# Hybrid layer of gated linear attention and sliding-window attention with normalisation

A Trainium2 kernel in Tile, and a series of changes to it. Each change is traced through the code, then its result is given.

The kernel walks the sequence in blocks of `TB = 512` tokens and streams the weights in the order that `weight_order` lists, through two-slot `wr`, `wh` and `wl` tags (the two parts of the last four weights take `"g"` slots). Each weight and each projection input is split into a rounded high part and a low remainder, and `proj` sums their products in PSUM with 24 matmuls per unit. Gates, convolutions, a chunked recurrent state `S` and a windowed softmax run on VectorE, ScalarE and GpSimd between the matmuls, with keys and values of the window passed through the DRAM tiles `kd` and `vd`. Background generators emit work after a given number of ticks, where a tick is one `yield` of the projection being filled. Tile adds the semaphores, and a tile takes its slot at its first write.

## The inputs

The reference program's inputs, by name, type and shape:

~~~text
x: float32 [1, 2048, 1024]
meta_tokens: float32 [16, 1024]
w_in: float32 [1, 1024, 8720]
b_gate: float32 [1, 2048]
conv_w: float32 [1, 4, 3072]
a_log: float32 [1, 8]
dt_bias: float32 [1, 8]
gdn_norm_w: float32 [1, 128]
sinks: float32 [1, 16]
w_proj_a: float32 [1, 1024, 1024]
w_proj_b: float32 [1, 1024, 1024]
w_out: float32 [1, 1024, 1024]
ln_w: float32 [1, 1024]
ln_b: float32 [1, 1024]
~~~

## The kernel

This version passes the check below. Parts that the changes do not touch are left out, as marked.

~~~python
import heapq
import math
from contextlib import ExitStack
import numpy as np
import concourse.bass as bass
import concourse.tile as tile
from concourse import mybir
from concourse._compat import with_exitstack
F32 = mybir.dt.float32
F32R = mybir.dt.float32r
BF16 = mybir.dt.bfloat16
I32 = mybir.dt.int32
AF = mybir.ActivationFunctionType
ALU = mybir.AluOpType
AX = mybir.AxisListType
P = 128
D = 1024
SEQ = 2048
TB = 512
NK = 8
NC4 = TB // P
NM = 16
NH = 8
KV = 4
ALPHA = 2.0 ** 0.25
LN_EPS = 1e-5
U_QA, U_KA, U_VA, U_ZA, U_QB, U_KB, U_ZB, U_GA, U_GB, U_PA, U_PB = 0, 8, 16, 24, 32, 40, 42, 50, 58, 66, 74
MAGIC = float(0x5F3759DF)
LO = 3
CONV = (2, 1, 1)
DMA = (1, 3, 4, 1, 2, 4)
COLS = 2
GS = (26, 9)
NG = 6
RATES = (0.50, 0.60, 0.50, 0.60, 1.20)
SIDE = (0.60, 0.50, 0.50, 0.55, 0.35)
def weight_order(nblk):
    fm = lambda *us: [("fm", u) for u in us]
    conv = lambda g: [base + 2 * g + i for base in (U_KA, U_QA, U_VA) for i in range(2)]
    z = lambda g: [U_ZA + 2 * g, U_ZA + 2 * g + 1]
    swa = lambda kv: [base + 2 * kv + i for base in (U_QB, U_ZB) for i in range(2)]
    r, pool = [], set()
    for b in range(nblk):
        r += [("tm", i) for i in range(3)] + fm(*conv(0), U_KB, U_KB + 1)
        for g in range(4):
            r += fm(*(conv(g + 1) if g < 3 else swa(0)), *z(g))
        n = len(r)
        for kv in range(1, KV):
            r += fm(*swa(kv))
        for v in range(NG):
            r += fm(U_GA + v, U_GB + v, U_PA + v)
        pool.update(range(n, len(r)))
        r += fm(*(U_PB + v for v in range(NG)))
        for v in range(NG, 8):
            r += fm(U_GA + v, U_GB + v, U_PA + v, U_PB + v)
        r += [("wo", i) for i in range(8)]
    return r, pool
@with_exitstack
def hybrid_kernel(
    ctx: ExitStack,
    tc: tile.TileContext,
    xT: bass.AP,
    xtok: bass.AP,
    xmT: bass.AP,
# ... lines 65 to 80 left out
    slope: bass.AP,
    out_: bass.AP,
):
    nc = tc.nc
    ctx.enter_context(tc.manual_schedule())
    V, A, G, T, SY = nc.vector, nc.scalar, nc.gpsimd, nc.tensor, nc.sync
    seq = xtok.shape[0]
    nblk = seq // TB
    cp = ctx.enter_context(tc.tile_pool(name="cp", bufs=1))
    wp = ctx.enter_context(tc.tile_pool(name="wp", bufs=2))
    xp = ctx.enter_context(tc.tile_pool(name="xp", bufs=8))
    gp = ctx.enter_context(tc.tile_pool(name="gp", bufs=GS[0]))
    sp = ctx.enter_context(tc.tile_pool(name="sp", bufs=GS[1]))
    tp = ctx.enter_context(tc.tile_pool(name="tp", bufs=2))
    pa = ctx.enter_context(tc.tile_pool(name="pa", bufs=4, space=bass.MemoryType.PSUM))
    pp = ctx.enter_context(tc.tile_pool(name="pp", bufs=4, space=bass.MemoryType.PSUM))
    dp = ctx.enter_context(tc.tile_pool(name="dp", bufs=1, space=bass.MemoryType.DRAM))
    dq = ctx.enter_context(tc.tile_pool(name="dq", bufs=4, space=bass.MemoryType.DRAM))
    cnt = [0]
    def nm(s):
        cnt[0] += 1
        return f"{s}_{cnt[0]}"
    def g4(shape, dt=F32):
        return gp.tile(shape, dt, tag="g", name=nm("g"))
    def y4(shape, dt=F32):
        return gp.tile(shape, dt, tag="g", name=nm("y"))
    def s2(shape, dt=F32):
        return sp.tile(shape, dt, tag="s", name=nm("s"))
    def tiny(shape, tag, bufs=None):
        if bufs is None:
            bufs = 1 if tag[0] == "m" and tag not in ("mn", "mv") or tag[:2] == "gm" and tag[-1] not in "eg" else 2
        return tp.tile(shape, F32, tag=tag, name=nm(tag), bufs=bufs)
    def bank(pool=None):
        if pool is None:
            return pp.tile([P, 512], F32, tag="ps", name=nm("ps"))
        return pool.tile([P, 512], F32, tag="acc", name=nm("acc"))
    f = lambda ap: ap.bitcast(F32)
    def split_lo(out_, src, hi, pool=False):
        eng = G if pool else V
        eng.tensor_tensor(out=out_, in0=src, in1=f(hi), op=ALU.subtract)
    S = [cp.tile([P, 2, P], F32, name=f"S{g}") for g in range(4)]
    carry = cp.tile([P, 24, 3], F32, name="carry")
    junk = cp.tile([P, P], F32, name="junk")
    kmt = cp.tile([P, 2, KV, NM], F32R, name="kmt")
    xm = cp.tile([P, NK, 32], F32R, name="xm")
    kd = dp.tile([2, 2 * P, seq], F32, name="kd")
    vd = dp.tile([NM + seq, KV, 2, 64], F32, name="vd")
    def rsqrt_small(dst, x, shp, tag):
        hx = tiny(shp, tag + "h")
        it = tp.tile(shp, I32, tag=tag + "i", name=nm(tag + "i"))
        t = tiny(shp, tag + "t")
        V.tensor_scalar(out=it, in0=x.bitcast(I32), scalar1=1, scalar2=None, op0=ALU.logical_shift_right)
        V.tensor_scalar(out=dst.bitcast(I32), in0=it, scalar1=-1.0, scalar2=MAGIC, op0=ALU.mult, op1=ALU.add)
        V.tensor_scalar(out=hx, in0=x, scalar1=-0.5, scalar2=None, op0=ALU.mult)
        for _ in range(3):
            V.tensor_tensor(out=t, in0=dst, in1=dst, op=ALU.mult)
            V.tensor_tensor(out=t, in0=t, in1=hx, op=ALU.mult)
            V.scalar_tensor_tensor(out=dst, in0=t, scalar=1.5, in1=dst, op0=ALU.add, op1=ALU.mult)
    wlist, on_pool = weight_order(nblk)
    raws, parts = {}, {}
    state = {"dma": 0, "split": 0, "use": 0, "more": 0}
    def w_src(key):
        if key[0] == "tm":
            n = 2 if key[1] == 2 else 3
            return wtm[:, 3 * key[1]:3 * key[1] + n, :], [P, n, 272]
        if key[0] == "wo":
            return wo[key[1] // 4, :, 2 * (key[1] % 4):2 * (key[1] % 4) + 2, :], [P, 2, 512]
        return wfm[key[1]], [P, NK, P]
    clock = {"now": 0, "n": 0}
    waiting = []
    def bg(gen, after=0):
        if after:
            clock["n"] += 1
            heapq.heappush(waiting, (clock["now"] + after, clock["n"], gen))
            return
        try:
            r = next(gen)
        except StopIteration:
            return
        if callable(r):
            def poll(r=r):
                while not r():
                    yield 3
                bg(gen)
            bg(poll())
            return
        bg(gen, r)
    def tick():
        clock["now"] += 1
        while waiting and waiting[0][0] <= clock["now"]:
            bg(heapq.heappop(waiting)[2])
    def until(cond):
        while not cond():
            yield
    def run(fill, streams=(), rates=()):
        due = [0.0] * len(streams)
        for g_ in fill:
            for _ in g_:
                tick()
                for i, s in enumerate(streams):
                    due[i] += rates[i]
                    if due[i] >= 1.0:
                        due[i] -= 1.0
                        next(s, None)
    def drain(gen):
        for _ in gen:
            tick()
    def series(*gens):
        for g_ in gens:
            yield from g_
    def next_dma():
        i = state["dma"]
        if i < len(wlist) and i < state["use"] + state["more"] + 2:
            src, shape = w_src(wlist[i])
            raw = wp.tile(shape, F32, tag="wr", name=nm("wr"))
            SY.dma_start(out=raw, in_=src)
            raws[i] = (raw, shape)
            state["dma"] += 1
    def next_split():
        i = state["split"]
        if i >= len(wlist) or i >= state["use"] + state["more"] + 1:
            return
        state["split"] += 1
        raw, shape = raws.pop(i)
        keep = i >= len(wlist) - 4
        hi = g4(shape, F32R) if keep else wp.tile(shape, F32R, tag="wh", name=nm("wh"))
        A.activation(hi, raw, AF.Copy)
        lo = g4(shape, F32R) if keep else wp.tile(shape, F32R, tag="wl", name=nm("wl"))
        parts[i] = (hi, lo, raw)
        if i in on_pool:
            split_lo(lo, raw, hi, True)
            return
        if i:
            yield LO
        split_lo(lo, raw, hi)
    def get_w(key, keep=False):
        i = state["use"]
        assert wlist[i] == key, (wlist[i], key)
        state["use"] += 1
        if not keep:
            next_dma()
        bg(next_split())
        hi, lo, raw = parts.pop(i)
        return (hi, lo, raw) if keep else (hi, lo)
    def proj(u, rh, rl, done, meta=None):
        wh, wl, raw = get_w(("fm", u), True) if meta is not None else (*get_w(("fm", u)), None)
        ps = bank(pa)
        n = 0
        for w_, rs in ((wh, (rh, rl)), (wl, (rh,))):
            for k, r_ in ((k, r_) for k in range(NK) for r_ in rs):
                T.matmul(ps, w_[:, k, :], r_(k), start=(n == 0), stop=(n == 3 * NK - 1))
                n += 1
                if meta is not None and n == 12:
                    pm = bank(pa)
                    for k_ in range(NK):
                        a = 32 * (k_ % 4)
                        T.matmul(pm[a:a + 32, :P], f(xm[:, k_, :]), raw[:, k_, :], start=k_ < 4, stop=k_ >= 4, tile_position=(0, a))
                    raw = None
                    next_dma()
                if n % 6 == 0 and n < 3 * NK:
                    yield
        def end():
            if meta is not None:
                ms = s2([P, P])
                A.activation(ms, pm[:, :P], AF.Copy)
                yield 3
                pf = pm[:, 256:256 + NM]
                T.matmul(pf, ms, i8, start=True, stop=True)
                meta(pf)
            yield from done(ps)
        bg(end())
        yield
    def gates_math(src, n, pr, res):
        shp = [pr, n, NH]
        sg = f"gm{n}"
        be = tiny(shp, sg + "be")
        V.tensor_scalar(out=be, in0=src[:, :, 0:8], scalar1=-80.0, scalar2=None, op0=ALU.max)
        u = tiny(shp, sg + "u")
        V.tensor_tensor(out=u, in0=src[:, :, 8:16], in1=dtt[:pr].unsqueeze(1).to_broadcast(shp), op=ALU.add)
        nu = tiny(shp, sg + "nu")
        V.scalar_tensor_tensor(out=nu, in0=u, scalar=-1.0, in1=u, op0=ALU.mult, op1=ALU.min)
        A.activation(be, be, AF.Exp, scale=-1.0)
        w = tiny(shp, sg + "w")
        A.activation(w, nu, AF.Exp)
        yield 6
        V.tensor_scalar(out=be, in0=be, scalar1=1.0, scalar2=None, op0=ALU.add)
        V.reciprocal(out=be, in_=be)
        t = tiny(shp, sg + "t")
        V.tensor_scalar(out=t, in0=w, scalar1=2.0, scalar2=None, op0=ALU.add)
        V.reciprocal(out=t, in_=t)
        V.tensor_tensor(out=t, in0=t, in1=w, op=ALU.mult)
        z = tiny(shp, sg + "z")
        V.tensor_tensor(out=z, in0=t, in1=t, op=ALU.mult)
        pl = tiny(shp, sg + "pl")
        V.tensor_scalar(out=pl, in0=z, scalar1=2.0 / 17, scalar2=2.0 / 15, op0=ALU.mult, op1=ALU.add)
        for c in (13, 11, 9, 7, 5, 3, 1):
            V.tensor_tensor(out=pl, in0=pl, in1=z, op=ALU.mult)
            V.tensor_scalar(out=pl, in0=pl, scalar1=2.0 / c, scalar2=None, op0=ALU.add)
        V.tensor_tensor(out=pl, in0=pl, in1=t, op=ALU.mult)
        V.scalar_tensor_tensor(out=pl, in0=u, scalar=0.0, in1=pl, op0=ALU.max, op1=ALU.add)
        gg = tiny(shp, sg + "g")
        V.tensor_tensor(out=gg, in0=pl, in1=expa[:pr].unsqueeze(1).to_broadcast(shp), op=ALU.mult)
        yield 3
        res["b"], res["g"] = be, gg
    meta = {}
    def meta_tok(psm):
        ms = s2([32, 272])
        V.tensor_copy(ms, psm[:32, :272])
# ... lines 289 to 292 left out
        pv = pf[:NM, :256].rearrange("p (k d) -> p k d", k=KV)
        A.activation(vm[:, :, 0, :], pv, AF.Copy)
        V.tensor_tensor(out=vm[:, :, 1, :], in0=pv, in1=f(vm[:, :, 0, :]), op=ALU.subtract)
        bm = tiny([NM, 1, 16], "bm")
        V.tensor_copy(bm[:, 0, :], pf[:NM, 256:272])
        yield 1
        SY.dma_start(out=vd[0:NM], in_=f(vm))
        r = {}
        yield from gates_math(bm, 1, NM, r)
        yield 2
        pe = bank()
        T.matmul(pe[:NM, :NH], strict[:NM, :NM], r["g"][:, 0, :], start=True, stop=True)
        es = cp.tile([NM, NH], F32, name="esm")
        A.activation(es, pe[:NM, :NH], AF.Exp)
        bk = cp.tile([NM, 2, NH], F32, name="bgm")
        V.tensor_copy(bk[:, 0, :], r["b"][:, 0, :])
        V.tensor_copy(bk[:, 1, :], r["g"][:, 0, :])
        meta["b"], meta["g"], meta["es"] = bk[:, 0, :], bk[:, 1, :], es
    def meta_kb(u):
        def go(pf):
            for i in range(2):
                kv = 2 * u + i
                src = pf[64 * i:64 * i + 64, :NM]
                A.activation(kmt[0:64, 0, kv, :], src, AF.Copy)
                A.activation(kmt[64:128, 0, kv, :], src, AF.Copy)
                for a in (0, 64):
                    V.tensor_tensor(out=kmt[a:a + 64, 1, kv, :], in0=src, in1=f(kmt[64 * i:64 * i + 64, 0, kv, :]), op=ALU.subtract)
        return go
    def meta_conv(g, mstage, kind):
        base = (U_KA, U_VA)[kind] + 2 * g
        acc = tiny([P, 2, NM], "macc")
        tmp = tiny([P, 2, NM], "mtmp")
        for tap in range(4):
            wv = cw[:, base:base + 2, tap].unsqueeze(2).to_broadcast([P, 2, NM])
            V.tensor_tensor(out=tmp if tap else acc, in0=mstage[:, 2 * kind:2 * kind + 2, tap:tap + NM], in1=wv, op=ALU.mult)
            if tap:
                V.tensor_tensor(out=acc, in0=acc, in1=tmp, op=ALU.add)
        yield 2
        th = tiny([P, 2, NM], "mth")
        A.activation(th, acc, AF.Tanh, scale=0.5)
        yield 2
        km = tiny([P, 2, NM], "mkm")
        V.scalar_tensor_tensor(out=km, in0=th, scalar=1.0, in1=acc, op0=ALU.add, op1=ALU.mult)
        yield 2
        pt = bank()
        for i in range(2):
            T.transpose(out=pt[:NM, i * P:i * P + P], in_=km[:, i, :], identity=ident)
        kt = g4([NM, 2, P])
        A.activation(kt, pt[:NM, 0:256].rearrange("p (h d) -> p h d", h=2), AF.Copy)
        return km, kt
    def meta_heads(g, mstage, ok):
        h0 = 2 * g
        yield lambda: ok("kT", 1) and "es" in meta
        km, kt = yield from meta_conv(g, mstage, 0)
        pk = bank()
# ... lines 348 to 350 left out
        G.tensor_tensor(
            out=gt,
            in0=tri[:NM, :NM].unsqueeze(1).to_broadcast([NM, 2, NM]),
            in1=meta["g"][:, h0:h0 + 2].unsqueeze(2).to_broadcast([NM, 2, NM]),
            op=ALU.mult,
        )
# ... lines 357 to 360 left out
        pe = bank()
        T.matmul(pe[:NM, :32], strict[:NM, :NM], gt, start=True, stop=False)
        T.matmul(pe[:NM, :32], identb, maskb.unsqueeze(1).to_broadcast([NM, 2, NM]), start=False, stop=True)
        E = tiny([NM, 32], "mE")
        A.activation(E, pe[:NM, :32], AF.Exp)
# ... lines 366 to 378 left out
        LT = tiny([NM, 2, NM], "mLT")
# ... lines 380 to 383 left out
        d1 = dq.tile([2, NM, NM], F32, tag="md1", name=nm("md1"))
# ... lines 385 to 391 left out
        for j in range(NM - 1):
            n, r = j + 1, NM - 1 - j
            V.tensor_tensor(out=tm[:, :n, :r], in0=X[:, :n, j:j + 1].to_broadcast([2, n, r]),
                            in1=L[:, j:j + 1, j + 1:].to_broadcast([2, n, r]), op=ALU.mult)
            V.tensor_tensor(out=X[:, :n, j + 1:], in0=X[:, :n, j + 1:], in1=tm[:, :n, :r], op=ALU.add)
            if j % 5 == 4:
                yield 2
        yield 1
        d2 = dq.tile([2, NM, NM], F32, tag="md2", name=nm("md2"))
        SY.dma_start(out=d2, in_=X)
        yield 3
        XT = tiny([NM, 2, NM], "mXT")
# ... lines 404 to 407 left out
        R = s2([NM, 2, P])
# ... lines 409 to 417 left out
        yield 2
        pS = bank()
        for hh in range(2):
            T.matmul(pS[:, hh * P:hh * P + P], kt[:, hh, :], wc[:, hh, :], start=True, stop=True)
        V.tensor_copy(S[g], pS[:, 0:256].rearrange("p (h d) -> p h d", h=2))
        meta["S", g] = True
    def load_x(b, q, dst, lag):
        xh, xl = dst
        raw = y4([P, 2, TB])
        SY.dma_start(out=raw, in_=xT[:, 2 * q:2 * q + 2, b * TB:(b + 1) * TB])
        if lag:
            yield lag
        h = xp.tile([P, 2, TB], F32R, tag="x", name=nm("xh"))
        A.activation(h, raw, AF.Copy)
        if lag:
            yield 2
        l = xp.tile([P, 2, TB], F32R, tag="x", name=nm("xl"))
        split_lo(l, raw, h)
        xh.append(h)
        xl.append(l)
    nextx = ([], [])
    for q in range(4):
        for _ in load_x(0, q, nextx, 0):
            pass
        if q < 2:
            next_dma()
        if q == 0:
            xmr = s2([P, NK, NM])
            SY.dma_start(out=xmr, in_=xmT)
            for _ in next_split():
                pass
        if q == 1:
            A.activation(xm[:, :, 0:NM], xmr, AF.Copy)
            V.tensor_tensor(out=xm[:, :, NM:32], in0=xmr, in1=f(xm[:, :, 0:NM]), op=ALU.subtract)
    cm = cp.tile([P, 3, P], F32, name="cm")
    SY.dma_start(out=cm, in_=cmat)
# ... lines 454 to 456 left out
    ones = cp.tile([P, P], F32, name="ones")
    V.memset(ones, 1.0)
    strictr = cp.tile([P, P], F32R, name="strictr")
    V.tensor_copy(strictr, strict)
    identb = cp.tile([NM, NM], BF16, name="identb")
    V.tensor_copy(identb, ident[:NM, :NM])
    maskb = cp.tile([NM, NM], BF16, name="maskb")
    V.tensor_scalar(out=maskb, in0=tri[:NM, :NM], scalar1=-1.0, scalar2=1e30, op0=ALU.add, op1=ALU.mult)
    i8 = cp.tile([P, NM], F32, name="i8")
    V.tensor_reduce(out=i8, in_=ident.rearrange("p (a m) -> p m a", m=NM), op=ALU.add, axis=AX.X)
    i2 = i8[0:32]
    cw = cp.tile([P, 24, 4], F32, name="cw")
    SY.dma_start(out=cw, in_=convw)
    expa = cp.tile([P, NH], F32, name="expa")
    SY.dma_start(out=expa, in_=alog.to_broadcast([P, NH]))
    A.activation(expa, expa, AF.Exp)
    V.tensor_scalar(out=expa, in0=expa, scalar1=-1.0, scalar2=None, op0=ALU.mult)
    dtt = cp.tile([P, NH], F32, name="dtt")
    SY.dma_start(out=dtt, in_=dtb.to_broadcast([P, NH]))
    gw = cp.tile([P, 1], F32, name="gw")
    SY.dma_start(out=gw, in_=gnw)
    snk = cp.tile([P, 8], F32, name="snk")
    SY.dma_start(out=snk, in_=sinks)
    nsnk = cp.tile([P, 8], F32, name="nsnk")
    V.tensor_scalar(out=nsnk, in0=snk, scalar1=-1.0, scalar2=None, op0=ALU.mult)
    bg_ = cp.tile([P, 16], F32, name="bg_")
    SY.dma_start(out=bg_, in_=bgate)
    V.tensor_scalar(out=bg_, in0=bg_, scalar1=0.5, scalar2=None, op0=ALU.mult)
    xi = cp.tile([P, 8, 32], F32, name="xi")
    SY.dma_start(out=xi, in_=xinit)
    md = cp.tile([P, NM], F32, name="md")
    SY.dma_start(out=md, in_=mdist)
    slp = cp.tile([P, 8], F32, name="slp")
    SY.dma_start(out=slp, in_=slope)
    def block(b, nextx):
        t0 = b * TB
        first, last = b == 0, b == nblk - 1
        xh, xl = nextx
        fxh = lambda k: xh[k // 2][:, k % 2, :]
        fxl = lambda k: xl[k // 2][:, k % 2, :]
        gates = {}
        def tokens():
            accs = [bank(pa) for _ in range(3)] + [bank()]
            psm = bank() if first else None
            for kq in range(3):
                wh, wl = get_w(("tm", kq))
                n = min(3, NK - 3 * kq)
                for lo in (False, True):
                    for k4 in range(n):
                        k = 3 * kq + k4
                        for c in range(NC4):
                            xa = fxh(k)[:, c * P:(c + 1) * P]
                            xb = fxl(k)[:, c * P:(c + 1) * P]
                            if lo:
                                T.matmul(accs[c][:, :272], xa, wl[:, k4, :], start=False, stop=k == NK - 1)
                            else:
                                T.matmul(accs[c][:, :272], xa, wh[:, k4, :], start=k == 0, stop=False)
                                T.matmul(accs[c][:, :272], xb, wh[:, k4, :], start=False, stop=False)
                        if first and lo:
                            T.matmul(psm[:32, :272], xm[:, k, :], wh[:, k4, :], start=k == 0, stop=False)
                            T.matmul(psm[:32, :272], xm[:, k, :], wl[:, k4, :], start=False, stop=k == NK - 1)
                        if lo is (k4 == 0) and k < NK - 1 or not lo and k4 == 1:
                            yield
            def end():
                ba = tiny([P, NC4, 16], "ba")
                for c in range(NC4):
                    V.tensor_copy(ba[:, c, :], accs[c][:, 256:272])
                bg(gates_math(ba, NC4, P, gates))
                vs = []
                for c in range(NC4):
                    vst = s2([P, KV, 2, 64], F32R)
                    pv = accs[c][:, :256].rearrange("p (k d) -> p k d", k=KV)
                    A.activation(vst[:, :, 0, :], pv, AF.Copy)
                    vs.append((vst, pv))
                yield 4
                for c, (vst, pv) in enumerate(vs):
                    V.tensor_tensor(out=vst[:, :, 1, :], in0=pv, in1=f(vst[:, :, 0, :]), op=ALU.subtract)
                yield 5
                for c, (vst, pv) in enumerate(vs):
                    SY.dma_start(out=vd[NM + t0 + c * P:NM + t0 + (c + 1) * P], in_=f(vst))
# ... lines 537 to 540 left out
        def decays():
# ... lines 542 to 551 left out
            gh = tp.tile([P, NC4, NH], F32R, tag="gh", name=nm("gh"), bufs=2)
# ... lines 553 to 556 left out
        def k_b(u):
            def done(ps):
                kh = s2([P, TB], F32R)
                A.activation(kh, ps, AF.Copy)
                yield 1
                kl = s2([P, TB], F32R)
                V.tensor_tensor(out=kl, in0=ps, in1=f(kh), op=ALU.subtract)
                yield 6
                SY.dma_start(out=kd[0, u * P:(u + 1) * P, t0:t0 + TB], in_=f(kh))
                SY.dma_start(out=kd[1, u * P:(u + 1) * P, t0:t0 + TB], in_=f(kl))
            return proj(U_KB + u, fxh, fxl, done, meta_kb(u) if first else None)
        gr = [dict() for _ in range(4)]
        sr = [dict() for _ in range(KV)]
        def lazy(d, key, i, dt=F32):
            def get():
                if key not in d:
                    d[key] = g4([P, 2, TB], dt)
                d["ok", key, i] = True
                return d[key][:, i, :]
            return get
        def conv_unit(s, dst, mdst):
            def mgo(pf):
                if mdst is not None:
                    A.activation(mdst, pf[:, :NM], AF.Copy)
                A.activation(carry[:, s, :], pf[:, NM - 3:NM], AF.Copy)
            def done(ps):
                st = tp.tile([P, TB + 4], F32, tag="st", name=nm("st"))
# ... lines 584 to 598 left out
        def silu_unit(u, dst):
            def done(ps):
                th = s2([P, TB])
                A.activation(th, ps, AF.Tanh, scale=0.5)
                yield 5
                V.scalar_tensor_tensor(out=dst(), in0=th, scalar=1.0, in1=ps, op0=ALU.add, op1=ALU.mult)
            return proj(u, fxh, fxl, done)
        def z_units(g):
            return [silu_unit(U_ZA + 2 * g + hh, lazy(gr[g], "zs", hh)) for hh in range(2)]
        def stage_a(g):
            d, h0 = gr[g], 2 * g
            ms = None
            if first:
                ms = d["ms"] = tiny([P, 4, NM + 3], "mstage", 2)
                G.memset(ms, 0.0)
                bg(meta_heads(g, ms, lambda key, i: ("ok", key, i) in d))
            r = [conv_unit(U_KA + h0 + hh, lazy(d, "kT", hh), ms[:, hh, 3:] if first else None) for hh in range(2)]
            r += [conv_unit(U_QA + h0 + hh, lazy(d, "qT", hh), None) for hh in range(2)]
            r += [conv_unit(U_VA + h0 + hh, lazy(d, "vT", hh), ms[:, 2 + hh, 3:] if first else None) for hh in range(2)]
            return r
        def stage_b0(g):
# ... lines 620 to 628 left out
            def end():
                yield 3
                E = g4([P, 2, TB])
                for hh in range(2):
                    pm = bank()
                    for i, gt in enumerate(gts):
                        T.matmul(pm, strictr, gt[:, hh].rearrange("p c i -> p (c i)"), start=i == 0, stop=i == 1)
                    A.activation(E[:, hh, :], pm, AF.Exp)
                    yield 1
                    G.tensor_tensor(out=E[:, hh, :].rearrange("p (c i) -> p c i", c=NC4), in0=E[:, hh, :].rearrange("p (c i) -> p c i", c=NC4),
                                    in1=tri.unsqueeze(1).to_broadcast([P, NC4, P]), op=ALU.mult)
                d["E"] = E
            bg(end())
        def stage_b1(g):
# ... lines 643 to 656 left out
            LT = g4([P, 2 * NC4, P])
# ... lines 658 to 661 left out
            E = d["E"]
# ... lines 663 to 680 left out
        def inverse(g):
            d = gr[g]
            LT = d["LT"]
            before = lambda key: g == 0 or gr[g - 1] is None or key in gr[g - 1]
            yield DMA[0]
            d1 = dq.tile([4, 8, 32, 32], F32, tag="d1", name=nm("d1"), bufs=2)
# ... lines 687 to 689 left out
            L = g4([P, 32, 32])
# ... lines 691 to 694 left out
            X = tiny([P, 8, 32], "X", 1)
# ... lines 696 to 705 left out
            d2 = dq.tile([4, 8, 8, 4, 32], F32, tag="d2", name=nm("d2"), bufs=2)
# ... lines 707 to 710 left out
            XT = tiny([P, 8, 32], "XT", 1)
# ... lines 712 to 753 left out
        def stage_c(g):
# ... lines 755 to 759 left out
            XN = tiny([P, 8, 32], "XN", 1)
# ... lines 761 to 774 left out
            Y = tiny([P, 8, 32], "Y", 1)
# ... lines 776 to 806 left out
            def out(c, pks, wd):
                yield 2
                for hh in range(2):
                    T.matmul(pks[:, hh * P:hh * P + P], attn[:, hh, c, :], wd[:, 0, hh, :], start=True, stop=True)
                yield 2
                V.tensor_tensor(out=o[:, :, c, :], in0=pks[:, 0:256].rearrange("p (h d) -> p h d", h=2), in1=o[:, :, c, :], op=ALU.add)
                yield 1
                for hh in range(2):
                    A.activation(junk, o[:, hh, c, :], AF.Square, accum_out=so[:, hh, c:c + 1])
                d["so", c] = True
            for c in range(NC4):
# ... lines 818 to 820 left out
                R = s2([P, 2, P])
# ... lines 822 to 841 left out
                for hh in range(2):
                    V.scalar_tensor_tensor(out=S[g][:, hh, :], in0=S[g][:, hh, :], scalar=eg[:, 2, c, h0 + hh:h0 + hh + 1],
                                           in1=pu[:, hh * P:hh * P + P], op0=ALU.mult, op1=ALU.add)
                bg(out(c, pks, wd))
                yield
            def end():
                yield lambda: ("so", NC4 - 1) in d
                V.scalar_tensor_tensor(out=so, in0=so, scalar=1.0 / P, in1=sq, op0=ALU.mult, op1=ALU.add)
                ro = tiny([P, 2, NC4], "ro")
                rsqrt_small(ro, so, [P, 2, NC4], "rs")
                for hh in range(2):
                    for c in range(NC4):
                        V.tensor_scalar(out=o[:, hh, c, :], in0=o[:, hh, c, :], scalar1=ro[:, hh, c:c + 1], scalar2=None, op0=ALU.mult)
                yield 1
                d["o"] = o
                yield from stage_y(g)
            bg(end(), 1)
        def stage_y(g):
            d = gr[g]
# ... lines 861 to 870 left out
            yield 2
            yh = y4([P, 2, TB], F32R)
            A.activation(yh, zs, AF.Copy)
            yield 5
            yl = y4([P, 2, TB], F32R)
            split_lo(yl, zs, yh)
            ya.append((yh, yl))
        def swa_proj(kv):
            d = sr[kv]
            def q_unit(rt):
                def done(ps):
                    q = g4([P, 8, 2, 64], F32R)
                    for i in range(2):
                        src = ps[64 * i:64 * i + 64, :].rearrange("p (c t) -> p c t", c=8)
                        A.activation(q[0:64, :, i, :], src, AF.Copy, scale=-0.125)
                    yield 2
                    for i in range(2):
                        src = ps[64 * i:64 * i + 64, :].rearrange("p (c t) -> p c t", c=8)
                        V.scalar_tensor_tensor(out=q[64:128, :, i, :], in0=src, scalar=-0.125, in1=f(q[0:64, :, i, :]), op0=ALU.mult, op1=ALU.subtract)
                    d["q", rt] = q
                return proj(U_QB + 2 * kv + rt, fxh, fxl, done)
            return [q_unit(0), q_unit(1)] + [silu_unit(U_ZB + 2 * kv + i, lazy(d, "zs", i)) for i in range(2)]
        def swa_load(kv, cp2):
            d = sr[kv]
            if cp2 == 0:
                d["bias"] = g4([P, 2, 2, 208])
                SY.dma_start(out=d["bias"], in_=swab[kv])
            n0 = 8 * b + 2 * cp2
            KX = g4([P, 2, 2, 208], F32R)
            VX = s2([P, 2, 2, 2 * 64], F32R)
            starts = []
            for ch in range(2):
                n = n0 + ch
                s = max(0, 2 - n) * 64
                starts.append(s)
                ka = (n - 2) * 64 + s
                kn = 192 - s
                r0 = 64 * kv
                for a in (0, 64):
                    SY.dma_start(out=f(KX[a:a + 64, :, ch, s:192]), in_=kd[:, r0:r0 + 64, ka:ka + kn].rearrange("l d t -> d l t"))
                kt = (208 - s) // 2
                SY.dma_start(out=f(VX[0:kt, ch, 0, :]), in_=vd[NM + ka:NM + ka + kt, kv].rearrange("t l d -> t (l d)"))
                SY.dma_start(out=f(VX[0:kn - kt, ch, 1, :]), in_=vd[NM + ka + kt:NM + ka + kn, kv].rearrange("t l d -> t (l d)"))
                SY.dma_start(out=f(VX[kn - kt:kt, ch, 1, :]), in_=vd[0:NM, kv].rearrange("t l d -> t (l d)"))
            for l in range(2):
                G.tensor_copy(KX[:, l, :, 192:208], f(kmt[:, l, kv, :]).unsqueeze(1).to_broadcast([P, 2, NM]))
            mo = tiny([P, 2, NM], "mo", 3)
            for ch in range(2):
                G.tensor_scalar(out=mo[:, ch, :], in0=md, scalar1=float(64 * (n0 + ch)), scalar2=None, op0=ALU.add)
            return KX, VX, starts, mo
        def swa_bias(kv, mo):
            for ch in range(2):
                G.tensor_tensor(
                    out=sr[kv]["bias"][:, ch, :, 192:208], in0=mo[:, ch:ch + 1, :].to_broadcast([P, 2, NM]),
                    in1=slp[:, 2 * kv:2 * kv + 2].unsqueeze(2).to_broadcast([P, 2, NM]), op=ALU.mult)
        def swa_front(kv, cp2, KX, VX, starts, mo):
            d = sr[kv]
            bias = d["bias"]
            Pt = g4([P, 2, 2, 208])
            mn = tiny([P, 2, 2], "mn", 3)
            m2 = tiny([P, 2, 2], "m2", 3)
            ls = tiny([P, 2, 2], "ls", 3)
            w = {"VX": VX, "starts": starts, "Pt": Pt, "n": 0}
            for ch in range(2):
                s = starts[ch]
                pS = bank()
                for rt in range(2):
                    o_ = pS[:, rt * 256 + s:rt * 256 + 208]
                    for l in range(2):
                        T.matmul(o_, d["q", rt][:, 2 * cp2 + ch], KX[:, l, ch, s:208], start=l == 0, stop=l == 1)
                for rt in range(2):
                    V.tensor_tensor_reduce(out=Pt[:, ch, rt, s:208], in0=pS[:, rt * 256 + s:rt * 256 + 208], in1=bias[:, ch, rt, s:208],
                                           scale=1.0, scalar=nsnk[:, 2 * kv + rt:2 * kv + rt + 1], op0=ALU.add, op1=ALU.min,
                                           accum_out=mn[:, ch, rt:rt + 1])
            V.tensor_tensor(out=m2, in0=mn, in1=snk[:, 2 * kv:2 * kv + 2].unsqueeze(1).to_broadcast([P, 2, 2]), op=ALU.add)
            def end():
                yield 2
                for ch in range(2):
                    s = starts[ch]
                    for rt in range(2):
                        A.activation(Pt[:, ch, rt, s:208], Pt[:, ch, rt, s:208], AF.Exp, scale=-1.0, bias=mn[:, ch, rt:rt + 1],
                                     accum_out=ls[:, ch, rt:rt + 1])
                A.activation(m2, m2, AF.Exp)
                yield 3
                V.tensor_tensor(out=ls, in0=ls, in1=m2, op=ALU.add)
                V.reciprocal(out=ls, in_=ls)
                for ch in range(2):
                    s = starts[ch]
                    for rt in range(2):
                        V.tensor_scalar(out=Pt[:, ch, rt, s:208], in0=Pt[:, ch, rt, s:208], scalar1=ls[:, ch, rt:rt + 1], scalar2=None, op0=ALU.mult)
                w["n"] = 1
            bg(end())
            return w
        def swa_turn(ch, w):
# ... lines 965 to 968 left out
            for j in range(2):
                for rt in range(2):
                    T.transpose(out=pT[0:kt, j * 256 + rt * P:j * 256 + rt * P + P], in_=Pt[:, ch, rt, s + j * kt:s + j * kt + kt], identity=ident)
            ph = s2([P, 512], F32R)
            A.activation(ph[0:kt], pT[0:kt], AF.Copy)
            def end():
                yield 1
                pl = s2([P, 512], F32R)
                V.tensor_tensor(out=pl[0:kt], in0=pT[0:kt], in1=f(ph[0:kt]), op=ALU.subtract)
                w["p", ch] = kt, ph, pl
            bg(end())
        def swa_vals(ch, w):
            kt, ph, pl = w["p", ch]
            VX = w["VX"]
            o_ = w["pO"].rearrange("p (h t) -> p h t", h=4)[:, :, ch * 64:ch * 64 + 64]
            T.matmul(o_, VX[0:kt, ch, 0, :], ph[0:kt, 0:256], start=True, stop=False)
            for j in range(2):
                T.matmul(o_[0:64], VX[0:kt, ch, j, 0:64], pl[0:kt, j * 256:j * 256 + 256], start=False, stop=False)
            T.matmul(o_, VX[0:kt, ch, 1, :], ph[0:kt, 256:512], start=False, stop=True)
        def swa_out(kv, cp2, w):
            zs, pO = sr[kv]["zs"], w["pO"]
            os_ = s2([64, 512])
            A.activation(os_, pO[64:128], AF.Copy)
            V.tensor_tensor(out=os_, in0=pO[0:64], in1=os_, op=ALU.add)
            for hf in range(2):
                sl = slice(64 * hf, 64 * hf + 64)
                tt = slice(cp2 * P, cp2 * P + P)
                V.tensor_tensor(out=zs[sl, :, tt], in0=os_[:, hf * 256:hf * 256 + 256].rearrange("p (h t) -> p h t", h=2), in1=zs[sl, :, tt], op=ALU.mult)
            if cp2 < 3:
                return
            def end():
                yield 3
                yh = y4([P, 2, TB], F32R)
                A.activation(yh, zs, AF.Copy)
                yield 2
                yl = y4([P, 2, TB], F32R)
                split_lo(yl, zs, yh)
                yb.append((yh, yl))
            sr[kv] = None
            bg(end())
        seqn = [(kv, c) for kv in range(KV) for c in range(4)]
        ld = []
        def swa_first():
            ld.extend(swa_load(*seqn[i]) for i in range(2))
            return
            yield
        def swa():
            yield from until(lambda: ("q", 1) in sr[0] and len(ld) == 2)
            swa_bias(0, ld[0][3])
            nxt = swa_front(*seqn[0], *ld.pop(0))
            yield
            late = None
            for i, (kv, cp2) in enumerate(seqn):
                w = nxt
                if i + 2 < len(seqn):
                    ld.append(swa_load(*seqn[i + 2]))
                if i + 1 < len(seqn):
                    k2 = seqn[i + 1][0]
                    yield from until(lambda: ("q", 1) in sr[k2])
                    swa_bias(k2, ld[0][3])
                    nxt = swa_front(*seqn[i + 1], *ld.pop(0))
                    yield
                yield from until(lambda: w["n"])
                swa_turn(0, w)
                yield
                if late is not None:
                    late()
                    yield
# ... lines 1037 to 1041 left out
                yield
                def late(kv=kv, cp2=cp2, w=w):
                    swa_vals(1, w)
                    swa_out(kv, cp2, w)
# ... lines 1046 to 1052 left out
        def gate_unit(u, br):
            def done(ps):
                if br == 0:
                    gt_[u] = g4([P, 2, TB])
                A.activation(gt_[u][:, br, :], ps, AF.Tanh, scale=0.5, bias=bg_[:, 8 * br + u:8 * br + u + 1])
                return
                yield
            return proj((U_GB if br else U_GA) + u, fxh, fxl, done)
# ... lines 1061 to 1081 left out
            def go():
                y = ya if br == 0 else yb
                yield from until(lambda: len(y) == KV)
                fy = fb if br else fa
                yield from proj((U_PB if br else U_PA) + u, fy(0), fy(1), done)
            return go()
        def project(nx):
# ... lines 1089 to 1094 left out
            def norm_params():
                lw = y4([P, D])
                SY.dma_start(out=lw, in_=lnw.to_broadcast([P, D]))
                lb = y4([P, D])
                SY.dma_start(out=lb, in_=lnb.to_broadcast([P, D]))
                return lw, lb
            def scale(n, mv):
                var = tiny([P, n], "var")
                V.tensor_scalar(out=var, in0=mv[:, :, 1], scalar1=16.0 * LN_EPS, scalar2=None, op0=ALU.add)
                rs = tiny([P, n], "lrs")
                rsqrt_small(rs, var, [P, n], "ln")
                nmr = tiny([P, n], "nmr")
                V.scalar_tensor_tensor(out=nmr, in0=mv[:, :, 0], scalar=-1.0, in1=rs, op0=ALU.mult, op1=ALU.mult)
                return rs, nmr
# ... lines 1109 to 1123 left out
            def norm_row(c, params):
# ... lines 1125 to 1131 left out
                for h in range(2):
                    sl = slice(512 * h, 512 * h + 512)
                    E_ = V if c == NC4 - 1 else G
# ... lines 1135 to 1137 left out
            def sums(c, half, acc):
                sl = slice(half * 512, half * 512 + 512)
                V.scalar_tensor_tensor(out=xr[c][:, sl], in0=xr[c][:, sl], scalar=4.0 * ALPHA, in1=acc, op0=ALU.mult, op1=ALU.add)
            def stats(c, half):
                V.bn_stats(out=bss[c][:, half, :], in_=xr[c][:, half * 512:half * 512 + 512])
# ... lines 1143 to 1161 left out
                def end():
                    for c in range(NC4):
                        sums(c, half, accs[c])
                    for c in range(NC4):
                        yield 1
                        stats(c, half)
                    if half == 1:
                        yield from norm()
                bg(end())
                yield
            def half_by_rows():
                ws = [get_w(("wo", 4 + kq)) for kq in range(4)]
                params = norm_params()
                for c in range(NC4):
# ... lines 1176 to 1182 left out
                    def end(c=c, acc=acc):
                        sums(c, 1, acc)
                        stats(c, 1)
                        norm_row(c, params)
                        return
                        yield
                    bg(end())
                    yield
            def terms(acc, c, kq, k2, wh, wl, lo):
                ah = mix[kq][0][:, k2, c * P:(c + 1) * P]
                al = mix[kq][1][:, k2, c * P:(c + 1) * P]
                if lo:
                    T.matmul(acc, ah, wl[:, k2, :], start=False, stop=kq == 3 and k2 == 1)
                else:
                    T.matmul(acc, ah, wh[:, k2, :], start=kq == 0 and k2 == 0, stop=False)
                    T.matmul(acc, al, wh[:, k2, :], start=False, stop=False)
# ... lines 1199 to 1224 left out
def _layout(inp):
# ... lines 1226 to 1279 left out
    o["mdist"] = (np.tile(i, 2)[:, None] + 16 - np.arange(16)[None, :]).astype(f32)
    o["slope"] = sl
    return {k: np.ascontiguousarray(v) for k, v in o.items()}
_NAMES = ["xT", "xtok", "xmT", "wfm", "wtm", "wo", "convw", "alog", "dtb", "gnw", "sinks", "bgate", "lnw", "lnb",
          "cmat", "xinit", "xminit", "swab", "mdist", "slope"]
def kernel(**inputs):
# ... lines 1286 to 1291 left out
    for name in _NAMES:
        arr = lay[name]
        arrays[f"in_{name}_dram"] = arr
        args.append(nc.dram_tensor(f"in_{name}_dram", arr.shape, mybir.dt.from_np(arr.dtype), kind="ExternalInput").ap())
    seq = lay["xtok"].shape[0]
    res = nc.dram_tensor("out_0_dram", (seq, D), F32, kind="ExternalOutput").ap()
# ... lines 1298 to 1302 left out
~~~

## The check

Each version is built for the chip and then run in the instruction-level simulator with its race detector on. The run must end, and the outputs must be finite and agree with the reference within bounds. A version can fail by a data race (a PSUM bank conflict among them), a semaphore race, a deadlock, NaN or inf, wrong values, a read of memory that it has not written, or a refusal by the build. The simulator fills memory that was never written with NaN and refuses most reads of bytes that still belong to an earlier tile. Tile gives a tile its slot at its first write; tiles of one tag take their slots in the order in which the code first writes them, while other ready work may be reordered; a deadlock over slots is found when the kernel is built.

## Change 1, to the kernel above

~~~diff
--- before.py
+++ after.py
@@ -906,8 +906,8 @@
                 ka = (n - 2) * 64 + s
                 kn = 192 - s
                 r0 = 64 * kv
-                for a in (0, 64):
-                    SY.dma_start(out=f(KX[a:a + 64, :, ch, s:192]), in_=kd[:, r0:r0 + 64, ka:ka + kn].rearrange("l d t -> d l t"))
+                SY.dma_start(out=f(KX[0:64, :, ch, s:192]), in_=kd[:, r0:r0 + 64, ka:ka + kn].rearrange("l d t -> d l t"))
+                SY.dma_start(out=f(KX[64:128, 0, ch, s:192]), in_=kd[0, r0:r0 + 64, ka:ka + kn])
                 kt = (208 - s) // 2
                 SY.dma_start(out=f(VX[0:kt, ch, 0, :]), in_=vd[NM + ka:NM + ka + kt, kv].rearrange("t l d -> t (l d)"))
                 SY.dma_start(out=f(VX[0:kn - kt, ch, 1, :]), in_=vd[NM + ka + kt:NM + ka + kn, kv].rearrange("t l d -> t (l d)"))
~~~

The change loads both planes of `kd` into partitions 0 to 63 of `KX`, but only plane 0 into partitions 64 to 127. Two things are to be checked: whether the new load puts the same `kd[0]` rows and columns into `KX[64:128, 0, ch, s:192]` as before, and whether every element of `KX[:, l, ch, s:208]` that the `swa_front` matmuls read has been written.

The replaced loop issued, for `a = 64`, the view `kd[:, r0:r0 + 64, ka:ka + kn].rearrange("l d t -> d l t")`, whose plane `l = 0` is `kd[0]` with rows on partitions. The new load takes `kd[0, r0:r0 + 64, ka:ka + kn]` into `KX[64:128, 0, ch, s:192]`: 64 rows onto 64 partitions, with `kn = 192 - s` columns on both sides. Plane 0 arrives unchanged.

Plane 1 is loaded on partitions 0 to 63 only, while `G.tensor_copy` still fills columns 192 to 207 of both planes on all partitions. `swa_load` therefore leaves `KX[64:128, 1, ch, s:192]` unwritten. In the first `swa_front`, with `b`, `cp2` and `ch` all 0, `s` is 128. The `l = 0` matmul reads written data. The `l = 1` matmul then reads `KX[:, l, ch, s:208]` on 128 partitions, and columns 128 to 191 of the upper 64 are bytes of a shared `"g"` slot that this tile never wrote.

On a chip that leftover would be multiplied by `q[64:128]` and added to the scores.

Verdict: it reads memory that it has not written, or goes out of bounds.

Result: the version read memory that it had not written, or went out of bounds.

~~~text
RuntimeError: Attempt to read data for sbuf tensor g_700_4062 (id: 533) accessed memory that's potentially conflicting with
  - g_346_1990 (line 104, id: 292)
~~~

## Change 2, to the kernel above

~~~diff
--- before.py
+++ after.py
@@ -315,8 +315,7 @@
                 src = pf[64 * i:64 * i + 64, :NM]
                 A.activation(kmt[0:64, 0, kv, :], src, AF.Copy)
                 A.activation(kmt[64:128, 0, kv, :], src, AF.Copy)
-                for a in (0, 64):
-                    V.tensor_tensor(out=kmt[a:a + 64, 1, kv, :], in0=src, in1=f(kmt[64 * i:64 * i + 64, 0, kv, :]), op=ALU.subtract)
+                V.tensor_tensor(out=kmt[0:64, 1, kv, :], in0=src, in1=f(kmt[64 * i:64 * i + 64, 0, kv, :]), op=ALU.subtract)
         return go
     def meta_conv(g, mstage, kind):
         base = (U_KA, U_VA)[kind] + 2 * g
~~~

The change makes `meta_kb` write the low part of the meta keys into partitions 0 to 63 of `kmt` only, where it wrote both halves. Two things are to be checked: whether every element of `kmt[:, l, kv, :]` that `swa_load` copies into `KX` has been written, and whether `kmt[0:64, 1, kv, :]` still receives `src` minus the matching rounded key for both `i`.

`swa_load` runs `G.tensor_copy(KX[:, l, :, 192:208], f(kmt[:, l, kv, :])` for `l` 0 and 1, and the leading `:` takes all 128 partitions. In `meta_kb`, two `A.activation` calls fill plane 0 on partitions 0 to 63 and 64 to 127, so the `l = 0` copy reads written keys. For plane 1 the loop over `(0, 64)` has become one subtraction into `kmt[0:64, 1, kv, :]`. That leaves `kmt[64:128, 1, kv, :]` unwritten: 16 elements for each of four `kv`, on 64 partitions. The `l = 1` copy reads half of its partitions from there, and the read is refused before any matmul sees the result. On a chip the leftover contents would enter the scores of the 16 meta keys.

The surviving subtraction takes `src`, which is `pf[64 * i:64 * i + 64, :NM]`, and `kmt[64 * i:64 * i + 64, 0, kv, :]`, the rounded copy on the same partitions. This holds for `i` 0 and 1, with `kv = 2 * u + i`, so the lower half keeps its values.

Verdict: it reads memory that it has not written, or goes out of bounds.

Result: the version read memory that it had not written, or went out of bounds.

~~~text
RuntimeError: Attempt to read data for sbuf tensor kmt_91 (id: 12) accessed memory that's partially uninitialized
~~~

## Change 3, to the kernel above

~~~diff
--- before.py
+++ after.py
@@ -272,11 +272,9 @@
         z = tiny(shp, sg + "z")
         V.tensor_tensor(out=z, in0=t, in1=t, op=ALU.mult)
         pl = tiny(shp, sg + "pl")
-        V.tensor_scalar(out=pl, in0=z, scalar1=2.0 / 17, scalar2=2.0 / 15, op0=ALU.mult, op1=ALU.add)
-        for c in (13, 11, 9, 7, 5, 3, 1):
-            V.tensor_tensor(out=pl, in0=pl, in1=z, op=ALU.mult)
-            V.tensor_scalar(out=pl, in0=pl, scalar1=2.0 / c, scalar2=None, op0=ALU.add)
-        V.tensor_tensor(out=pl, in0=pl, in1=t, op=ALU.mult)
+        V.tensor_scalar(out=pl, in0=z, scalar1=2.0 / 17, scalar2=None, op0=ALU.mult)
+        for c in (15, 13, 11, 9, 7, 5, 3, 1):
+            V.scalar_tensor_tensor(out=pl, in0=pl, scalar=2.0 / c, in1=z if c > 1 else t, op0=ALU.add, op1=ALU.mult)
         V.scalar_tensor_tensor(out=pl, in0=u, scalar=0.0, in1=pl, op0=ALU.max, op1=ALU.add)
         gg = tiny(shp, sg + "g")
         V.tensor_tensor(out=gg, in0=pl, in1=expa[:pr].unsqueeze(1).to_broadcast(shp), op=ALU.mult)
@@ -424,7 +422,12 @@
     def load_x(b, q, dst, lag):
         xh, xl = dst
         raw = y4([P, 2, TB])
-        SY.dma_start(out=raw, in_=xT[:, 2 * q:2 * q + 2, b * TB:(b + 1) * TB])
+        ks = (slice(0, 1), slice(1, 2)) if b == q == 0 else (slice(0, 2),)
+        src = xT[:, 2 * q:2 * q + 2, b * TB:(b + 1) * TB]
+        for k in ks:
+            SY.dma_start(out=raw[:, k], in_=src[:, k])
+            if len(ks) > 1 and k is ks[0]:
+                next_dma()
         if lag:
             yield lag
         h = xp.tile([P, 2, TB], F32R, tag="x", name=nm("xh"))
~~~

The change folds each polynomial step of `gates_math` into one `scalar_tensor_tensor`, and splits the first load of `load_x` into two DMAs with a `next_dma` between them. Two things are to be checked: whether the new loop leaves in `pl` the same polynomial times `t`, and whether the additional `next_dma` call keeps weight loads in `wlist` order within the two `wr` slots, with `raws[0]` set before `next_split`.

The new code starts from `2/17 * z` and runs eight steps of `(pl + 2/c) * in1`. For `c` from 15 down to 3, `in1` is `z`, which builds the terms `2/15` to `2/3` by Horner's rule. At `c = 1` the step adds 2 and multiplies by `t`. The old code added `2/15` first, ran seven multiply-add pairs ending in `+ 2`, then multiplied by `t`. Both leave the degree-8 polynomial in `z` times `t`. Each step's output covers exactly the elements of its input `pl`, so updating in place is elementwise.

`ks` has two slices only when `b == q == 0`; the two DMAs fill `raw[:, 0:1]` and `raw[:, 1:2]`, and the activation comes after both. Between them `next_dma` loads weight 0 and sets `raws[0]`. The call after `load_x` loads weight 1, since 1 < 0 + 0 + 2, and `next_split` then pops `raws[0]`. At `q == 1` the test 2 < 2 is false, so nothing is loaded. Two raw tiles fill two `wr` slots, and weight 2 follows in the first `get_w`, after the split of weight 0 was emitted.

Verdict: it passes the check.

Result: the version passed the check.

## Change 4, to the kernel above

~~~diff
--- before.py
+++ after.py
@@ -315,8 +315,7 @@
                 src = pf[64 * i:64 * i + 64, :NM]
                 A.activation(kmt[0:64, 0, kv, :], src, AF.Copy)
                 A.activation(kmt[64:128, 0, kv, :], src, AF.Copy)
-                for a in (0, 64):
-                    V.tensor_tensor(out=kmt[a:a + 64, 1, kv, :], in0=src, in1=f(kmt[64 * i:64 * i + 64, 0, kv, :]), op=ALU.subtract)
+                V.tensor_tensor(out=kmt[0:64, 1, kv, :], in0=src, in1=f(kmt[64 * i:64 * i + 64, 0, kv, :]), op=ALU.subtract)
         return go
     def meta_conv(g, mstage, kind):
         base = (U_KA, U_VA)[kind] + 2 * g
@@ -906,14 +905,14 @@
                 ka = (n - 2) * 64 + s
                 kn = 192 - s
                 r0 = 64 * kv
-                for a in (0, 64):
-                    SY.dma_start(out=f(KX[a:a + 64, :, ch, s:192]), in_=kd[:, r0:r0 + 64, ka:ka + kn].rearrange("l d t -> d l t"))
+                SY.dma_start(out=f(KX[0:64, :, ch, s:192]), in_=kd[:, r0:r0 + 64, ka:ka + kn].rearrange("l d t -> d l t"))
+                SY.dma_start(out=f(KX[64:128, 0, ch, s:192]), in_=kd[0, r0:r0 + 64, ka:ka + kn])
                 kt = (208 - s) // 2
                 SY.dma_start(out=f(VX[0:kt, ch, 0, :]), in_=vd[NM + ka:NM + ka + kt, kv].rearrange("t l d -> t (l d)"))
                 SY.dma_start(out=f(VX[0:kn - kt, ch, 1, :]), in_=vd[NM + ka + kt:NM + ka + kn, kv].rearrange("t l d -> t (l d)"))
                 SY.dma_start(out=f(VX[kn - kt:kt, ch, 1, :]), in_=vd[0:NM, kv].rearrange("t l d -> t (l d)"))
-            for l in range(2):
-                G.tensor_copy(KX[:, l, :, 192:208], f(kmt[:, l, kv, :]).unsqueeze(1).to_broadcast([P, 2, NM]))
+            G.tensor_copy(KX[:, 0, :, 192:208], f(kmt[:, 0, kv, :]).unsqueeze(1).to_broadcast([P, 2, NM]))
+            G.tensor_copy(KX[0:64, 1, :, 192:208], f(kmt[0:64, 1, kv, :]).unsqueeze(1).to_broadcast([64, 2, NM]))
             mo = tiny([P, 2, NM], "mo", 3)
             for ch in range(2):
                 G.tensor_scalar(out=mo[:, ch, :], in0=md, scalar1=float(64 * (n0 + ch)), scalar2=None, op0=ALU.add)
~~~

The change stops writing the low-part plane of `kmt` and `KX` on partitions 64 to 127, narrowing the subtraction, the DMAs and the GpSimd copies. Two things are to be checked: whether the narrowed `G.tensor_copy` calls read only written elements of `kmt`, and whether every element of `KX[:, l, ch, s:208]` that the `swa_front` matmuls read is written for both values of `l`.

`G.tensor_copy(KX[:, 0, :, 192:208], f(kmt[:, 0, kv, :])` reads plane 0 on 128 partitions, and the two `A.activation` calls in `meta_kb` write both halves of it. The other copy reads `kmt[0:64, 1, kv, :]`, which the single subtraction writes for `i` 0 and 1, with `kv = 2 * u + i`. The unwritten `kmt[64:128, 1, kv, :]` is outside both copies, so they read written elements only.

In `KX`, plane 0 gets columns `s:192` from the two DMAs and 192 to 207 from the first copy, on all partitions. Plane 1 gets the same columns on partitions 0 to 63 alone. `swa_front` still loops `for l in range(2)` and passes `KX[:, l, ch, s:208]`. With `b`, `cp2` and `ch` all 0, `s` is 128, so the first `l = 1` matmul reads 80 columns on partitions 64 to 127 that `swa_load` never wrote. They are old bytes of a slot of the shared `"g"` tag, and the read is refused. On a chip these bytes, multiplied by `q[64:128]`, would enter every score.

Verdict: it reads memory that it has not written, or goes out of bounds.

Result: the version read memory that it had not written, or went out of bounds.

~~~text
RuntimeError: Attempt to read data for sbuf tensor g_700_4058 (id: 533) accessed memory that's potentially conflicting with
  - g_346_1986 (line 104, id: 292)
~~~
